# A change to a kernel

A Trainium2 kernel in Tile for eight cores. Each change is traced through the code before it is run; then its result is given, and at the end why.

## The inputs

From the reference program:

~~~python
D_MODEL = 1024
BATCH = 1
SEQ = 1024
DEPTH = 1
SSD_EXPAND = 2
SSD_D_INNER = SSD_EXPAND * D_MODEL
SSD_HEAD_DIM = 64
SSD_N_HEADS = SSD_D_INNER // SSD_HEAD_DIM
SSD_N_GROUPS = 4
SSD_HEADS_PER_GROUP = SSD_N_HEADS // SSD_N_GROUPS
SSD_D_STATE = 128
SSD_CONV_WIDTH = 4
SSD_CHUNK = 128
SSD_CONV_DIM = SSD_D_INNER + 2 * SSD_N_GROUPS * SSD_D_STATE
DT_MIN = 1e-3
DT_MAX = 1e-1
SC_WIDTH = D_MODEL
SC_CONV_WIDTH = 3
N_BRANCHES = 2
D_FF = 2816
FFN_CONV_WIDTH = 3
EPS = 1e-6
IN_SPLIT_SIZES = (SSD_D_INNER, SSD_CONV_DIM, SSD_N_HEADS,
                  SC_WIDTH, SC_WIDTH, SC_WIDTH, N_BRANCHES * D_MODEL)
D_IN_PROJ = sum(IN_SPLIT_SIZES)
kernel_name = "hybrid_ssd_shortconv_adaln_block"
~~~

The reference program's inputs, by name, type and shape, before any split over the cores:

~~~text
x: bfloat16 [1, 1024, 1024]
c: bfloat16 [1, 1024]
ada_w: bfloat16 [1, 1024, 6144]
ada_b: bfloat16 [1, 6144]
mix_pre_g: bfloat16 [1, 1024]
mix_post_g: bfloat16 [1, 1024]
w_in: bfloat16 [1, 1024, 10272]
ssd_conv_w: bfloat16 [1, 4, 3072]
ssd_conv_b: bfloat16 [1, 3072]
ssd_dt_bias: bfloat16 [1, 32]
ssd_a_log: bfloat16 [1, 32]
ssd_d: bfloat16 [1, 32]
ssd_norm_g: bfloat16 [1, 2048]
w_ssd_out: bfloat16 [1, 2048, 1024]
sc_conv_w: bfloat16 [1, 3, 1024]
w_sc_out: bfloat16 [1, 1024, 1024]
w_o: bfloat16 [1, 1024, 1024]
ffn_pre_g: bfloat16 [1, 1024]
ffn_post_g: bfloat16 [1, 1024]
w_up: bfloat16 [1, 1024, 5632]
ffn_conv_w: bfloat16 [1, 3, 5632]
ffn_conv_b: bfloat16 [1, 5632]
w_down: bfloat16 [1, 2816, 1024]
~~~

## The kernel

This version passes the check below. Lines that stand in the diff are not repeated here, as marked.

~~~python
import concourse.bass as bass
import concourse.tile as tile
from concourse import mybir
from contextlib import ExitStack
G = [list(range(8))]
BF = mybir.dt.bfloat16
F32 = mybir.dt.float32
AL = mybir.AluOpType
AF = mybir.ActivationFunctionType
MESH = ("core_a", "core_b", "hbm")
EPS = 1e-6
SYNC = mybir.DependencyInfo(mybir.DependencyClass.Sync, mybir.DependencyReason.DATA)
def input_shard_spec():
    return {"ada_w": (None, MESH, None), "c": (None, MESH)}
def kernel(tc, ins, outs):
    with ExitStack() as st:
        _body(tc, ins, outs, st)
def _body(tc, ins, outs, st):
    nc = tc.nc
# ... lines 20 to 25 stand in the diff
            inc = cc.remote_dma_broadcast_einops(dst, src, remote_sem=cc.sems[0], **{kind: pat})
            cc.wait_inc(cc.sems[0], inc, acquire=[dst])
    x_in, w_in = ins["x"][0], ins["w_in"][0]
    loads = []
    def load(out, in_, depth=4):
        d = nc.sync.dma_start(out=out, in_=in_)
        if len(loads) >= depth:
            tc.add_manual_dep(d.ins, loads[-depth].ins.name, SYNC, reason="bounded load queue")
        loads.append(d)
# ... lines 35 to 41 stand in the diff
    def mm():
        return psm.tile([128, 512], F32, name="mm")
    OB, OC, OX, OZ, OSB, OSC, OSH, OG, OD = 0, 128, 256, 512, 768, 896, 1024, 1152, 1408
# ... lines 45 to 53 stand in the diff
    load(adaw[:, 0:1024], ins["ada_w"][0, :, 0:1024])
    load(adaw[:, 1024:2048], ins["ada_w"][0, :, 1024:2048])
    rows = ea.tile([96, 128], BF, name="rows")
    rowS = ea.tile([5, 512], BF, name="rowS")
    rowC = ea.tile([3, 128], BF, name="rowC")
    rowF = ea.tile([4, 704], BF, name="rowF")
    r8 = lambda ap: ap.rearrange("(a p) -> a p", p=128)
    nc.scalar.dma_start(out=rows[0:48, :], in_=r8(ins["ada_b"][0]))
    nc.scalar.dma_start(out=rows[48:56, :], in_=r8(ins["mix_pre_g"][0]))
    ident = pers.tile([128, 128], BF, name="ident")
    ones = pers.tile([128, 128], BF, name="ones")
    tri = pers.tile([128, 128], BF, name="tri")
    slow = pers.tile([128, 128], BF, name="slow")
    pair = pers.tile([128, 128], F32, name="pair")
    mh = pers.tile([128, 4], F32, name="mh")
    nc.vector.memset(ones[:], 1.0)
    nc.vector.memset(mh[:], -0.5)
    nc.gpsimd.affine_select(out=ident[:], in_=ones[:], compare_op=AL.is_equal, fill=0.0, base=0,
                            pattern=[[-1, 128]], channel_multiplier=1)
    xts = []
    for t in range(8):
        xt = ea.tile([128, 1024], BF, name="xt%d" % t)
        load(xt[:], x_in[t * 128:(t + 1) * 128, :])
        xts.append(xt)
    wso = pers.tile([128, 16, 1024], BF, name="wso")
    wup = pers.tile([128, 8, 704], BF, name="wup")
    prmG = pers.tile([128, 96], F32, name="prmG")
    prmS = pers.tile([128, 4, 5], F32, name="prmS")
    prmC = pers.tile([128, 3], F32, name="prmC")
    prmF = pers.tile([128, 6, 4], F32, name="prmF")
    mod = pers.tile([128, 48], F32, name="mod")
    a1 = pers.tile([128, 8], F32, name="a1")
    a2 = pers.tile([128, 8], F32, name="a2")
    xres = pers.tile([128, 2, 512], BF, name="xres")
    gb1 = pers.tile([128, 512], BF, name="gb1")
    gb2 = pers.tile([128, 512], BF, name="gb2")
    grecv = pers.tile([128, 8, 2, 256], BF, name="grecv")
    screcv = [pers.tile([128, 8, 64], BF, name="screcv%d" % h) for h in range(2)]
    yrecv = [pers.tile([128, 8, 2, 64], BF, name="yrecv%d" % h) for h in range(2)]
    x1 = [pers.tile([128, 512], F32, name="x1_%d" % h) for h in range(2)]
    win = s1.tile([128, 8, 1412], BF, name="win")
    hT = s1.tile([128, 8, 1024], BF, name="hT")
    dtb = s1.tile([128, 4], BF, name="dtb")
    alog = s1.tile([128, 4], BF, name="alog")
    dcol0 = s1.tile([128, 2], BF, name="dcol0")
# ... lines 99 to 141 stand in the diff
    nc.vector.tensor_scalar(cf[:], cf[:], 0.5, 0.5, op0=AL.mult, op1=AL.add)
    nc.vector.tensor_tensor(cs[:], cf[:], cc_[:], op=AL.mult)
    def modpart(lo, hi):
        n = hi - lo
        mp = psf.tile([128, 32], F32, name="psc")
        for j in range(n):
            nc.tensor.matmul(mp[:, j:j + 1], adaw[:, (lo + j) * 128:(lo + j + 1) * 128], cs[:], start=True, stop=True)
        src = ea.tile([128, n], F32, name="msrc%d" % lo)
        dst = ea.tile([128, 8, n], F32, name="mdst%d" % lo)
        nc.vector.tensor_copy(src[:], mp[:, 0:n])
        exchange(dst[:], src[:], "repeat", "R p f -> S p R f")
        return dst
    def modsum(dst, lo, hi):
        nc.vector.tensor_reduce(mod[:, lo:hi], dst[:].rearrange("p r n -> p n r"), axis=mybir.AxisListType.X, op=AL.add)
        nc.vector.tensor_tensor(mod[:, lo:hi], mod[:, lo:hi], prmG[:, lo:hi], op=AL.add)
    m0 = modpart(0, 16)
    prt = psf.tile([128, 96], BF, name="tr")
# ... lines 159 to 207 stand in the diff
    state = s1.tile([128, 256], F32, name="state")
    cols = (OX, OX + 128, OB, OC)
    yT = [s1.tile([128, 2, 512], BF, name="yT%d" % h) for h in range(2)]
    scs = [s1.tile([128, 512], BF, name="scs%d" % h) for h in range(2)]
    chp = s1.tile([128, 2 + 1024], BF, name="chp")
    nc.gpsimd.memset(chp[:, 0:2], 0.0)
    def proj(col, n):
        p = mm()
        for k in range(8):
            nc.tensor.matmul(p[:], win[:, k, col:col + 128], hT[:, k, n * 512:(n + 1) * 512], start=(k == 0), stop=(k == 7))
        return p
    def xbc_part(i, n):
        p = proj(cols[i], n)
        o = 4 + n * 512
        nc.scalar.copy(upre[:, i, o:o + 512], p[:])
        acc = tmp.tile([128, 512], BF, name="cacc")
        nc.scalar.activation(acc[:], p[:], AF.Identity, scale=prmS[:, i, 3:4], bias=prmS[:, i, 4:5])
        for k in range(3):
            t2 = tmp.tile([128, 512], BF, name="ct")
            s = 3 - k
            nc.vector.tensor_scalar(t2[:], upre[:, i, o - s:o - s + 512], prmS[:, i, k:k + 1], None, op0=AL.mult)
            nc.vector.tensor_tensor(acc[:], acc[:], t2[:], op=AL.add)
        th = tmp.tile([128, 512], BF, name="th")
        nc.scalar.activation(th[:], acc[:], AF.Tanh)
        nc.vector.scalar_tensor_tensor(xbc[:, i, n * 512:(n + 1) * 512], th[:], 1.0, acc[:], op0=AL.add, op1=AL.mult)
    zs = {}
    def z_part(j, n):
        p = proj(OZ + j * 128, n)
        th = tmp.tile([128, 512], BF, name="th")
        nc.scalar.activation(th[:], p[:], AF.Tanh, scale=0.5)
        if j == 0:
            zs[n] = s1.tile([128, 2, 512], BF, name="zs")
        nc.vector.scalar_tensor_tensor(zs[n][:, j], th[:], 1.0, p[:], op0=AL.add, op1=AL.mult)
    def sc_part(n):
# ... lines 242 to 247 stand in the diff
        acc = tmp.tile([128, 512], BF, name="cacc")
        nc.vector.tensor_scalar(acc[:], chp[:, o:o + 512], prmC[:, 2:3], None, op0=AL.mult)
        for k in range(2):
            t2 = tmp.tile([128, 512], BF, name="ct")
# ... lines 252 to 257 stand in the diff
    gts = ea.tile([64, 2, 8, 256], BF, name="gts")
    dtx = s1.tile([128, 8, 4], F32, name="dtx")
    def gates(c):
        pg = mm()
        for k in range(8):
            nc.tensor.matmul(pg[:, 0:260], hT[:, k, c * 128:(c + 1) * 128], win[:, k, OG:OG + 260], start=(k == 0), stop=(k == 7))
        for b in range(2):
# ... lines 265 to 271 stand in the diff
        dtxf = dtx[:].rearrange("p c h -> p (c h)")
        nc.vector.tensor_scalar(ab[:], dtxf, -1.0, None, op0=AL.mult)
        nc.vector.tensor_tensor(ab[:], ab[:], dtxf, op=AL.max)
        nc.scalar.activation(e1[:], ab[:], AF.Exp, scale=-1.0)
# ... lines 276 to 282 stand in the diff
                                aex[:].unsqueeze(1).to_broadcast([128, 8, 4]), op=AL.mult)
        adtb = s1.tile([128, 32], BF, name="adtb")
        nc.vector.tensor_copy(adtb[:], adt[:])
        pd = psf.tile([128, 64], F32, name="psc")
        nc.tensor.matmul(pd[:, 0:32], slow[:], adtb[:], start=True, stop=True)
        nc.tensor.matmul(pd[:, 32:64], ones[:], adtb[:], start=True, stop=True)
# ... lines 289 to 340 stand in the diff
                for h in range(4):
                    hs = slice(h * 64, (h + 1) * 64)
                    nc.vector.scalar_tensor_tensor(state[:, hs], state[:, hs], dec[:, 32 + c * 4 + h:33 + c * 4 + h],
                                                   pst[:, hs], op0=AL.mult, op1=AL.add)
            stbs[c + 1] = tmp.tile([128, 256], BF, name="stb")
            nc.gpsimd.tensor_copy(stbs[c + 1][:], state[:])
        yd = tmp.tile([128, 2, 128], BF, name="yd")
        for j in range(2):
            nc.vector.scalar_tensor_tensor(yd[:, j], xbc[:, j, cs_], dcol[:, j:j + 1], py[:, j], op0=AL.mult, op1=AL.add)
        nc.vector.tensor_tensor(yT[n][:, :, ls], yd[:], zs[n][:, :, ls], op=AL.mult)
        if i4 == 3:
            exchange(yrecv[n][:], yT[n][:].rearrange("p c (s t) -> p c s t", s=8), "rearrange", "R p c S t -> S p R c t")
    def pairsum(s, name):
        p = psf.tile([128, 1], F32, name="psc")
        nc.tensor.matmul(p[:], pair[:], s[:], start=True, stop=True)
        r = L.tile([128, 1], F32, name=name)
        nc.vector.tensor_scalar(r[:], p[:], EPS, None, op0=AL.add)
        nc.gpsimd.tensor_tensor(r[:], r[:], mh[:, 0:1], op=AL.pow)
        return r
    r4 = lambda ap: ap.rearrange("p (r f) -> p r f", f=128)
    def s4_sc(th):
        p = mm()
        for r in range(8):
            for d in range(2):
                nc.tensor.matmul(p[d * 64:(d + 1) * 64, :], screcv[th][:, r], wsc[:, r, d * 512:(d + 1) * 512], start=(r == 0), stop=(r == 7))
        ysc = L.tile([128, 512], BF, name="ysc")
        nc.vector.scalar_tensor_tensor(r4(ysc[:]), grecv[:, 0:4, th, 128:256], 1.0, r4(p[:]), op0=AL.add, op1=AL.mult)
        return ysc
    def s4(th, ysc):
        yf = yrecv[th][:].rearrange("p r c t -> p (r c) t")
        sq = L.tile([128, 16, 64], BF, name="sq4")
        yg = L.tile([128, 16, 64], BF, name="yg")
        nc.scalar.activation(sq[:, 0:8], yf[:, 0:8], AF.Square)
        nc.vector.tensor_tensor(sq[:, 8:16], yf[:, 8:16], yf[:, 8:16], op=AL.mult)
# ... lines 375 to 380 stand in the diff
                for d in range(2):
                    nc.tensor.matmul(pq[d * 64:(d + 1) * 64, g:g + 1], sq[:, g * 4 + k], ones[:, 0:1], start=(k == 0), stop=(k == 3))
        rg = L.tile([128, 4], F32, name="rg")
        nc.vector.tensor_scalar(rg[:], pq[:], 1.0 / 512, EPS, op0=AL.mult, op1=AL.add)
# ... lines 385 to 390 stand in the diff
                    nc.tensor.matmul(p[d * 64:(d + 1) * 64, :], yg[:, g * 4 + k], wso[:, g * 4 + k, d * 512:(d + 1) * 512],
                                     start=(k == 0), stop=(k == 3))
            if g == 0:
                nc.scalar.activation(acc[:], p[:], AF.Copy, scale=rg[:, 0:1])
            else:
                nc.vector.scalar_tensor_tensor(acc[:], p[:], rg[:, g:g + 1], acc[:], op0=AL.mult, op1=AL.add)
# ... lines 397 to 407 stand in the diff
                nc.tensor.matmul(pm[d * 64:(d + 1) * 64, :], mixT[:, k % 4, (k // 4) * 64:(k // 4) * 64 + 64],
                                 wo[:, k, d * 512:(d + 1) * 512], start=(k == 0), stop=(k == 7))
# ... lines 410 to 424 stand in the diff
        h2s = L.tile([128, 8, 64], BF, name="h2s")
        for j in range(4):
            for d in range(2):
                kk = d * 4 + j
                o, i_ = h2s[:, kk], pt[:, j, d * 64:(d + 1) * 64]
                if d == 0:
                    nc.scalar.activation(o, i_, AF.Identity, scale=a2[:, kk:kk + 1], bias=mod[:, 24 + kk:25 + kk])
# ... lines 432 to 462 stand in the diff
    for i, (o, n) in enumerate(((0, 128), (128, 128), (256, 96), (352, 128), (480, 128), (608, 96))):
        small_params(prmF[0:n, i, :], rowF, o, n, 4)
    es.close()
    L = open_(sb("mid", reuse_waits="tile"))
    wsc = L.tile([128, 8, 1024], BF, name="wsc")
    wo = L.tile([128, 8, 1024], BF, name="wo")
# ... lines 469 to 494 stand in the diff
    wd = ff.tile([128, 2, 8, 1024], BF, name="wd")
    ups = [[ff.tile([128, 2 + 1024], BF, name="up%d%d" % (v, j)) for j in range(3)] for v in range(2)]
    h2[1] = ff.tile([128, 8, 8, 64], BF, name="h2_1")
    for v in range(2):
        for j in range(3):
            nc.gpsimd.memset(ups[v][j][:, 0:2], 0.0)
    JN = ((0, 128), (1, 128), (2, 96))
# ... lines 502 to 516 stand in the diff
            ac = ft.tile([128, 512], BF, name="ac%d" % v)
            p = mm()
            for k in range(8):
                nc.tensor.matmul(p[0:n, :], wup[:, k, col:col + n], h2[th][:, k].rearrange("p r t -> p (r t)"),
                                 start=(k == 0), stop=(k == 7))
            nc.scalar.copy(up[0:n, 2 + o:2 + o + 512], p[0:n, :])
            nc.scalar.activation(ac[0:n, :], p[0:n, :], AF.Identity, scale=prmF[0:n, pi, 2:3], bias=prmF[0:n, pi, 3:4])
            for k in range(2):
                t2 = ft.tile([128, 512], BF, name="ft2")
                nc.vector.tensor_scalar(t2[0:n, :], up[0:n, o + k:o + k + 512], prmF[0:n, pi, k:k + 1], None, op0=AL.mult)
                nc.vector.tensor_tensor(ac[0:n, :], ac[0:n, :], t2[0:n, :], op=AL.add)
            if v == 0:
                sg = ft.tile([128, 512], BF, name="sg")
                nc.scalar.activation(sg[0:n, :], ac[0:n, :], AF.Silu)
        dst = fA[:, j] if j < 2 else fB[0:n, :]
        nc.vector.tensor_tensor(dst, sg[0:n, :], ac[0:n, :], op=AL.mult)
        if j == 1:
# ... lines 534 to 565 stand in the diff
~~~

## The check

Each version is built for the chip and then run in the instruction-level simulator with its race detector on. The run must end, and the outputs must be finite and agree with the reference within bounds. A version can fail by a data race, a semaphore race, a deadlock, NaN or inf, wrong values, a read of memory that it has not written, or a refusal by the build. The simulator fills memory that was never written with NaN and refuses most reads of bytes that still belong to an earlier tile. Tile gives a tile its slot at its first write; tiles of one tag take their slots in the order in which the code first writes them, while other ready work may be reordered; a deadlock over slots is found when the kernel is built.

## Change 1, to the kernel above

~~~diff
--- before.py
+++ after.py
@@ -20,6 +20,8 @@
     pid = nc.partition_id()
     ds = bass.ds
     nstream = [0]
+    open_ = st.enter_context
+    open_(tc.manual_schedule(engines={mybir.EngineType.PE}))
     def exchange(dst, src, kind, pat):
         nstream[0] += 1
         with tc.collective(replica_groups=G, shared_outs=[dst], sems=1, stream="x%d" % nstream[0]) as cc:
@@ -35,7 +37,6 @@
         return d
     kp = lambda ap: ap.rearrange("(k p) n -> p k n", p=128)
     sb = lambda name, bufs=1, side=None, **kw: tc.sbuf_pool(name=name, bufs=bufs, side=side, **kw)
-    open_ = st.enter_context
     pers = open_(sb("pers"))
     psm = open_(tc.psum_pool(name="psm", bufs=3))
     psf = open_(tc.psum_pool(name="psf", bufs=1))
@@ -45,9 +46,9 @@
     s1s = ExitStack()
     s1 = s1s.enter_context(sb("s1", side="right"))
     tmp = s1s.enter_context(sb("tmp", bufs=2, side="right"))
+    mvp = s1s.enter_context(sb("mvp", bufs=5, side="right"))
     es = ExitStack()
     ea = es.enter_context(sb("early"))
-    xp = es.enter_context(sb("xt", bufs=3))
     cc_ = ea.tile([128, 1], BF, name="cc_")
     nc.scalar.dma_start(out=cc_[:], in_=ins["c"].rearrange("o p -> p o"))
     adaw = ea.tile([128, 6144], BF, name="adaw")
@@ -99,43 +100,46 @@
     grp = (pid // 2) * 128
     g0 = 8224
     sd = lambda out, in_: nc.sync.dma_start(out=out, in_=in_)
+    keep = tc.keep_in_program_order
+    pd_ = lambda out, in_: keep(nc.gpsimd.dma_start(out=out, in_=in_))
     def wload(dst, off, n):
         for hk in range(2):
             load(win[:, hk * 4:hk * 4 + 4, dst:dst + n], kp(w_in[hk * 512:hk * 512 + 512, ds(off, n)]))
     scw, scb = ins["ssd_conv_w"][0], ins["ssd_conv_b"]
-    wload(OB, grp + 4096, 128)
+    load(win[:, :, OD:OD + 4], kp(w_in[:, ds(pid * 4 + 5120, 4)]))
+    sd(dtb[:], ins["ssd_dt_bias"][:, ds(pid * 4, 4)].to_broadcast([128, 4]))
+    wload(OG, pid * 128 + g0, 128)
+    wload(OG + 128, pid * 128 + g0 + 1024, 128)
+    sd(alog[:], ins["ssd_a_log"][:, ds(pid * 4, 4)].to_broadcast([128, 4]))
+    wload(OC, grp + 4608, 128)
     for dst, off, n in ((256, grp + 2048, 128), (384, grp + 2560, 128), (0, pid * 256, 256)):
         sd(rowS[0:4, dst:dst + n], scw[:, ds(off, n)])
         sd(rowS[4:5, dst:dst + n], scb[:, ds(off, n)])
-    wload(OC, grp + 4608, 128)
+    wload(OB, grp + 4096, 128)
     wload(OX, pid * 256 + 2048, 256)
-    load(win[:, :, OD:OD + 4], kp(w_in[:, ds(pid * 4 + 5120, 4)]))
-    sd(dtb[:], ins["ssd_dt_bias"][:, ds(pid * 4, 4)].to_broadcast([128, 4]))
-    sd(alog[:], ins["ssd_a_log"][:, ds(pid * 4, 4)].to_broadcast([128, 4]))
-    wload(OG, pid * 128 + g0, 128)
-    wload(OG + 128, pid * 128 + g0 + 1024, 128)
     wload(OZ, pid * 256, 256)
-    for i in range(2):
-        for j in range(2):
-            sd(dcol0[i * 64:(i + 1) * 64, j:j + 1], ins["ssd_d"][:, ds(pid * 4 + 2 * j + i, 1)].to_broadcast([64, 1]))
     wload(OSC, pid * 128 + 6176, 128)
     wload(OSH, pid * 128 + 7200, 128)
     wload(OSB, pid * 128 + 5152, 128)
-    sd(rowC[:], ins["sc_conv_w"][0][:, ds(pid * 128, 128)])
     for i in range(4):
         load(adaw[:, 2048 + i * 1024:3072 + i * 1024], ins["ada_w"][0, :, 2048 + i * 1024:3072 + i * 1024])
-    sd(rows[56:64, :], r8(ins["ffn_pre_g"][0]))
-    sd(rows[64:72, :], r8(ins["mix_post_g"][0]))
-    sd(rows[72:80, :], r8(ins["ffn_post_g"][0]))
-    sd(rows[80:96, :], r8(ins["ssd_norm_g"][0]))
-    for dst, off in ((0, pid * 352), (352, pid * 352 + 2816)):
-        sd(rowF[0:3, dst:dst + 352], ins["ffn_conv_w"][0][:, ds(off, 352)])
-        sd(rowF[3:4, dst:dst + 352], ins["ffn_conv_b"][:, ds(off, 352)])
     for k in range(16):
         load(wso[:, k], ins["w_ssd_out"][0][k * 128:(k + 1) * 128, :])
-    for h in range(2):
-        for d in range(2):
-            sd(xres[d * 64:(d + 1) * 64, h, :], x_in[ds(pid * 64 + h * 512, 64), d * 512:(d + 1) * 512])
+    def pool_loads():
+        for i in range(2):
+            for j in range(2):
+                pd_(dcol0[i * 64:(i + 1) * 64, j:j + 1], ins["ssd_d"][:, ds(pid * 4 + 2 * j + i, 1)].to_broadcast([64, 1]))
+        pd_(rows[56:64, :], r8(ins["ffn_pre_g"][0]))
+        pd_(rows[64:72, :], r8(ins["mix_post_g"][0]))
+        pd_(rows[72:80, :], r8(ins["ffn_post_g"][0]))
+        pd_(rows[80:96, :], r8(ins["ssd_norm_g"][0]))
+        pd_(rowC[:], ins["sc_conv_w"][0][:, ds(pid * 128, 128)])
+        for dst, off in ((0, pid * 352), (352, pid * 352 + 2816)):
+            pd_(rowF[0:3, dst:dst + 352], ins["ffn_conv_w"][0][:, ds(off, 352)])
+            pd_(rowF[3:4, dst:dst + 352], ins["ffn_conv_b"][:, ds(off, 352)])
+        for h in range(2):
+            for d in range(2):
+                pd_(xres[d * 64:(d + 1) * 64, h, :], x_in[ds(pid * 64 + h * 512, 64), d * 512:(d + 1) * 512])
     cf = ea.tile([128, 1], F32, name="cf")
     cs = ea.tile([128, 1], BF, name="cs")
     nc.scalar.activation(cf[:], cc_[:], AF.Tanh, scale=0.5)
@@ -159,49 +163,46 @@
     nc.tensor.transpose(prt[:, 0:56], rows[0:56, :], ident[0:56, 0:56])
     nc.vector.tensor_copy(prmG[:, 0:56], prt[:, 0:56])
     dgs = []
+    sqs = {e: ea.tile([128, 1024], BF, name="sq" + e) for e in "ad"}
     for t in range(8):
         xt = xts[t]
-        sq = xp.tile([128, 1024], BF, name="sq")
-        ss = xp.tile([128, 1], F32, name="ss")
+        ss = ea.tile([128, 1], F32, name="ss%d" % t)
         if t not in (1, 4, 6):
-            nc.scalar.activation(sq[:], xt[:], AF.Square, scale=1.0 / 32, accum_out=ss[:])
+            nc.scalar.activation(sqs["a"][:], xt[:], AF.Square, scale=1.0 / 32, accum_out=ss[:])
         else:
-            nc.vector.scalar_tensor_tensor(sq[:], xt[:], 1.0 / 1024, xt[:], op0=AL.mult, op1=AL.mult, accum_out=ss[:])
+            nc.vector.scalar_tensor_tensor(sqs["d"][:], xt[:], 1.0 / 1024, xt[:], op0=AL.mult, op1=AL.mult, accum_out=ss[:])
         nc.vector.tensor_scalar(ss[:], ss[:], EPS, None, op0=AL.add)
         nc.gpsimd.tensor_tensor(ss[:], ss[:], mh[:, 0:1], op=AL.pow)
         dgt = ea.tile([128, 128], BF, name="dgt%d" % t)
         nc.vector.tensor_scalar(dgt[:], ident[:], ss[:], None, op0=AL.mult)
         dgs.append(dgt)
-    modsum(m0, 0, 16)
-    nc.vector.scalar_tensor_tensor(a1[:], mod[:, 8:16], 1.0, prmG[:, 48:56], op0=AL.add, op1=AL.mult)
-    for hf in range(2):
-        for kk in range(8):
-            pt = mm()
-            for t in range(4):
-                nc.tensor.matmul(pt[:, t * 128:(t + 1) * 128], xts[hf * 4 + t][:, kk * 128:(kk + 1) * 128], dgs[hf * 4 + t][:],
-                                 start=True, stop=True)
-            dsth = hT[:, kk, hf * 512:(hf + 1) * 512]
-            if kk % 2 == 0:
-                nc.scalar.activation(dsth, pt[:], AF.Identity, scale=a1[:, kk:kk + 1], bias=mod[:, kk:kk + 1])
-            else:
-                nc.vector.tensor_scalar(dsth, pt[:], a1[:, kk:kk + 1], mod[:, kk:kk + 1], op0=AL.mult, op1=AL.add)
-    nc.gpsimd.affine_select(out=tri[:], in_=ones[:], compare_op=AL.is_ge, fill=0.0, base=0,
-                            pattern=[[1, 128]], channel_multiplier=-1)
+        if t == 3:
+            modsum(m0, 0, 16)
+            nc.vector.scalar_tensor_tensor(a1[:], mod[:, 8:16], 1.0, prmG[:, 48:56], op0=AL.add, op1=AL.mult)
+    def hpart(hf, kk):
+        i = (hf * 8 + kk) % 6
+        pt = mm() if i % 2 == 0 else psf.tile([128, 512], F32, name=("pdf", "pea", "pyst")[i // 2])
+        for t in range(4):
+            nc.tensor.matmul(pt[:, t * 128:(t + 1) * 128], xts[hf * 4 + t][:, kk * 128:(kk + 1) * 128], dgs[hf * 4 + t][:],
+                             start=True, stop=True)
+        dsth = hT[:, kk, hf * 512:(hf + 1) * 512]
+        if kk % 2 == 0:
+            nc.scalar.activation(dsth, pt[:], AF.Identity, scale=a1[:, kk:kk + 1], bias=mod[:, kk:kk + 1])
+        else:
+            nc.vector.tensor_scalar(dsth, pt[:], a1[:, kk:kk + 1], mod[:, kk:kk + 1], op0=AL.mult, op1=AL.add)
+    keep(nc.gpsimd.affine_select(out=tri[:], in_=ones[:], compare_op=AL.is_ge, fill=0.0, base=0,
+                                 pattern=[[1, 128]], channel_multiplier=-1))
     nc.gpsimd.affine_select(out=slow[:], in_=ones[:], compare_op=AL.is_ge, fill=0.0, base=-1,
                             pattern=[[-1, 128]], channel_multiplier=1)
-    nc.gpsimd.memset(pair[:], 0.0)
+    keep(nc.gpsimd.memset(pair[:], 0.0))
     for b in (0, 64, -64):
         nc.gpsimd.affine_select(out=pair[:], in_=pair[:], compare_op=AL.not_equal, fill=1.0, base=b,
                                 pattern=[[-1, 128]], channel_multiplier=1)
+    pool_loads()
     def small_params(dst, src, o, n, r, scale=None):
         p = psf.tile([128, 8], BF, name="tr")
         nc.tensor.transpose(p[0:n, 0:r], src[:, o:o + n], ident[0:r, 0:r])
-        if scale is None:
-            nc.vector.tensor_copy(dst, p[0:n, 0:r])
-        else:
-            nc.vector.tensor_scalar(dst, p[0:n, 0:r], scale, None, op0=AL.mult)
-    for i in (2, 3, 0, 1):
-        small_params(prmS[:, i, :], rowS, i * 128, 128, 5, 0.5)
+        keep(nc.vector.tensor_scalar(dst, p[0:n, 0:r], scale or 1.0, None, op0=AL.mult))
     upre = s1.tile([128, 4, 4 + 1024], BF, name="upre")
     xbc = s1.tile([128, 4, 1024], BF, name="xbc")
     nc.gpsimd.memset(upre[:, :, 0:4], 0.0)
@@ -242,6 +243,7 @@
         p = proj(OSC, n)
         cb = tmp.tile([128, 512], BF, name="th")
         nc.scalar.copy(cb[:], p[:])
+        yield
         p = proj(OSH, n)
         o = 2 + n * 512
         nc.vector.tensor_tensor(chp[:, o:o + 512], cb[:], p[:], op=AL.mult)
@@ -252,6 +254,7 @@
             s = 2 - k
             nc.vector.tensor_scalar(t2[:], chp[:, o - s:o - s + 512], prmC[:, k:k + 1], None, op0=AL.mult)
             nc.vector.tensor_tensor(acc[:], acc[:], t2[:], op=AL.add)
+        yield
         p = proj(OSB, n)
         nc.vector.tensor_tensor(scs[n][:], acc[:], p[:], op=AL.mult)
         exchange(screcv[n][:], scs[n][:].rearrange("p (s t) -> p s t", s=8), "rearrange", "R p S t -> S p R t")
@@ -265,7 +268,7 @@
             nc.scalar.activation(gts[:, c // 4, 2 * (c % 4) + b], pg[b * 64:(b + 1) * 64, 0:256], AF.Tanh, scale=0.5)
         nc.vector.tensor_tensor(dtx[:, c], pg[:, 256:260], dtb[:], op=AL.add)
     w32 = lambda n: s1.tile([128, 32], F32, name=n)
-    dx, ab, e1, dt, adt, hdt, hdw = (w32(n) for n in ("dx", "ab", "e1", "dt", "adt", "hdt", "hdw"))
+    ab, e1, dt, adt, hdt, hdw = (w32(n) for n in ("ab", "e1", "dt", "adt", "hdt", "hdw"))
     dec = s1.tile([128, 64], F32, name="dec")
     dcol = s1.tile([128, 2], F32, name="dcol")
     def dt_chain():
@@ -276,7 +279,7 @@
         nc.scalar.activation(e1[:], e1[:], AF.Ln, bias=1.0)
         nc.vector.scalar_tensor_tensor(dt[:], dtxf, 0.0, e1[:], op0=AL.max, op1=AL.add)
         aex = s1.tile([128, 4], F32, name="aex")
-        nc.scalar.activation(aex[:], alog[:], AF.Exp)
+        keep(nc.scalar.activation(aex[:], alog[:], AF.Exp))
         nc.vector.tensor_scalar(aex[:], aex[:], -1.0, None, op0=AL.mult)
         dt3 = dt[:].rearrange("p (c h) -> p c h", h=4)
         nc.vector.tensor_tensor(adt[:].rearrange("p (c h) -> p c h", h=4), dt3,
@@ -289,52 +292,63 @@
         nc.scalar.activation(dec[:], pd[:], AF.Exp)
         nc.vector.tensor_scalar(hdt[:], dt[:], 0.5, None, op0=AL.mult)
         nc.vector.tensor_tensor(hdw[:], hdt[:], dec[:, 0:32], op=AL.mult)
-        nc.vector.tensor_scalar(dcol[:], dcol0[:], 0.5, None, op0=AL.mult)
-    stbs = {}
-    def chunk(c):
-        n, i4 = c // 4, c % 4
+        keep(nc.vector.tensor_scalar(dcol[:], dcol0[:], 0.5, None, op0=AL.mult))
+    stbs, pre = {}, {}
+    mvt = {}
+    def mvs():
+        for c in range(8):
+            mvt[c] = mvp.tile([128, 4, 128], BF, name="mv")
+            for h in range(4):
+                nc.gpsimd.tensor_scalar(mvt[c][:, h], tri[:], adt[:, c * 4 + h:c * 4 + h + 1], 1.0, op0=AL.mult, op1=AL.mult)
+    def cpre(c):
         cs_ = slice(c * 128, (c + 1) * 128)
-        ls = slice(i4 * 128, (i4 + 1) * 128)
         h4 = slice(c * 4, c * 4 + 4)
-        mv = tmp.tile([128, 4, 128], BF, name="mv")
-        for h in range(4):
-            nc.gpsimd.tensor_scalar(mv[:, h], tri[:], adt[:, c * 4 + h:c * 4 + h + 1], 1.0, op0=AL.mult, op1=AL.mult)
+        mv = mvt[c][:].rearrange("p h l -> p (h l)")
+        mT = tmp.tile([128, 4, 128], BF, name="mT")
         pdf = psf.tile([128, 512], F32, name="pdf")
-        pea = psf.tile([128, 512], F32, name="pea")
-        nc.tensor.matmul(pdf[:], slow[:], mv[:].rearrange("p h l -> p (h l)"), start=True, stop=True)
-        nc.tensor.matmul(pea[:], ones[:], mv[:].rearrange("p h l -> p (h l)"), start=True, stop=True)
-        mT = tmp.tile([128, 4, 128], BF, name="mT")
-        cea = tmp.tile([128, 4, 128], BF, name="cea")
+        nc.tensor.matmul(pdf[:], slow[:], mv, start=True, stop=True)
         nc.scalar.activation(mT[:].rearrange("p h l -> p (h l)"), pdf[:], AF.Exp)
-        if c > 0:
-            nc.scalar.activation(cea[:].rearrange("p h l -> p (h l)"), pea[:], AF.Exp)
         psc = psf.tile([128, 128], F32, name="psc")
         nc.tensor.matmul(psc[:], xbc[:, 2, cs_], xbc[:, 3, cs_], start=True, stop=True)
+        cea = None
+        if c > 0:
+            cea = tmp.tile([128, 4, 128], BF, name="cea")
+            pea = psf.tile([128, 512], F32, name="pea")
+            nc.tensor.matmul(pea[:], ones[:], mv, start=True, stop=True)
+            nc.scalar.activation(cea[:].rearrange("p h l -> p (h l)"), pea[:], AF.Exp)
         sm = tmp.tile([128, 128], BF, name="sm")
         nc.vector.tensor_tensor(sm[:], psc[:], tri[:], op=AL.mult)
         nc.vector.tensor_tensor(mT[:], mT[:], sm[:].unsqueeze(1).to_broadcast([128, 4, 128]), op=AL.mult)
         pt = psf.tile([128, 3, 128], BF, name="tr")
-        for i in range(3):
+        for i in (2, 0, 1):
             nc.tensor.transpose(pt[:, i], xbc[:, i, cs_], ident[:])
         xb = tmp.tile([128, 3, 128], BF, name="xb")
         nc.scalar.copy(xb[:], pt[:])
         xdt = tmp.tile([128, 4, 64], BF, name="xdt")
         xdw = tmp.tile([128, 4, 64], BF, name="xdw")
         xh = xb[:, 0:2].rearrange("p a (b c) -> p (a b) c", c=64)
+        if c < 7:
+            nc.gpsimd.tensor_tensor(xdw[:], xh, hdw[:, h4].unsqueeze(2).to_broadcast([128, 4, 64]), op=AL.mult)
         nc.gpsimd.tensor_tensor(xdt[:], xh, hdt[:, h4].unsqueeze(2).to_broadcast([128, 4, 64]), op=AL.mult)
-        nc.gpsimd.tensor_tensor(xdw[:], xh, hdw[:, h4].unsqueeze(2).to_broadcast([128, 4, 64]), op=AL.mult)
+        if c > 0:
+            nc.vector.tensor_tensor(cea[:], cea[:], xbc[:, 3, cs_].unsqueeze(1).to_broadcast([128, 4, 128]), op=AL.mult)
+        pre[c] = (mT, cea, xb, xdt, xdw)
+    def cpost(c):
+        n, i4 = c // 4, c % 4
+        cs_ = slice(c * 128, (c + 1) * 128)
+        ls = slice(i4 * 128, (i4 + 1) * 128)
+        mT, cea, xb, xdt, xdw = pre.pop(c)
         pyst = psf.tile([128, 512], F32, name="pyst")
         py = pyst[:, 0:256].rearrange("p (a b) -> p a b", a=2)
         pst = pyst[:, 256:512]
-        if c > 0:
-            nc.vector.tensor_tensor(cea[:], cea[:], xbc[:, 3, cs_].unsqueeze(1).to_broadcast([128, 4, 128]), op=AL.mult)
+        if c < 7:
+            nc.tensor.matmul(pst, xb[:, 2], xdw[:].rearrange("p h c -> p (h c)"), start=True, stop=True)
         for h in range(4):
             o = py[(h % 2) * 64:(h % 2) * 64 + 64, h // 2]
             nc.tensor.matmul(o, xdt[:, h], mT[:, h], start=True, stop=(c == 0))
             if c > 0:
                 nc.tensor.matmul(o, stbs[c][:, h * 64:(h + 1) * 64], cea[:, h], start=False, stop=True)
         if c < 7:
-            nc.tensor.matmul(pst, xb[:, 2], xdw[:].rearrange("p h c -> p (h c)"), start=True, stop=True)
             if c == 0:
                 nc.vector.tensor_copy(state[:], pst)
             else:
@@ -375,6 +389,7 @@
         for g in range(4):
             nc.vector.tensor_tensor(yg[:, g * 4:g * 4 + 4], yf[:, g * 4:g * 4 + 4],
                                     prmG[:, 80 + g * 4:84 + g * 4].unsqueeze(2).to_broadcast([128, 4, 64]), op=AL.mult)
+        yield
         pq = psf.tile([128, 4], F32, name="psc")
         for g in range(4):
             for k in range(4):
@@ -385,6 +400,7 @@
         nc.gpsimd.tensor_tensor(rg[:], rg[:], mh[:, 0:4], op=AL.pow)
         acc = L.tile([128, 512], F32, name="acc")
         for g in range(4):
+            yield
             p = mm()
             for k in range(4):
                 for d in range(2):
@@ -397,11 +413,13 @@
         mix = L.tile([128, 512], BF, name="mix")
         nc.vector.scalar_tensor_tensor(r4(mix[:]), grecv[:, 0:4, th, 0:128], 1.0, r4(acc[:]), op0=AL.add, op1=AL.mult)
         nc.vector.tensor_tensor(mix[:], mix[:], ysc[:], op=AL.add)
+        yield
         pt = psf.tile([128, 4, 128], BF, name="tr")
         for j in range(4):
             nc.tensor.transpose(pt[:, j], mix[:, j * 128:(j + 1) * 128], ident[:])
         mixT = L.tile([128, 4, 128], BF, name="mixT")
         nc.scalar.copy(mixT[:], pt[:])
+        yield
         pm = mm()
         for k in range(8):
             for d in range(2):
@@ -410,15 +428,18 @@
         s2 = L.tile([128, 1], F32, name="s2")
         junk = L.tile([128, 512], BF, name="junk")
         nc.scalar.activation(junk[:], pm[:], AF.Square, scale=0.5 / 32, accum_out=s2[:])
+        yield
         r2 = pairsum(s2, "r2")
         s3 = L.tile([128, 1], F32, name="s3")
         nc.vector.scalar_tensor_tensor(x1[th][:], pm[:], r2[:], gb1[:], op0=AL.mult, op1=AL.mult)
         nc.vector.tensor_tensor(x1[th][:], x1[th][:], xres[:, th], op=AL.add)
         junk = L.tile([128, 512], BF, name="junk")
         nc.scalar.activation(junk[:], x1[th][:], AF.Square, scale=1.0 / 32, accum_out=s3[:])
+        yield
         r3 = pairsum(s3, "r3")
         xn = L.tile([128, 512], BF, name="mix")
         nc.vector.tensor_scalar(xn[:], x1[th][:], r3[:], None, op0=AL.mult)
+        yield
         pt = psf.tile([128, 4, 128], BF, name="tr")
         for j in range(4):
             nc.tensor.transpose(pt[:, j], xn[:, j * 128:(j + 1) * 128], ident[:])
@@ -432,31 +453,51 @@
                 else:
                     nc.vector.tensor_scalar(o, i_, a2[:, kk:kk + 1], mod[:, 24 + kk:25 + kk], op0=AL.mult, op1=AL.add)
         exchange(h2[th][:], h2s[:], "repeat", "R p a b -> S p a R b")
-    for i in (2, 3, 0, 1):
+    for kk in range(8):
+        hpart(0, kk)
+    for c in range(4):
+        hpart(1, 2 * c)
+        hpart(1, 2 * c + 1)
+        gates(c)
+    for c in range(4, 8):
+        gates(c)
+    for i in (3, 2, 0, 1):
+        small_params(prmS[:, i, :], rowS, i * 128, 128, 5, 0.5)
+    exchange(grecv[0:64], gts[:], "rearrange", "R p h S f -> S p R h f")
+    xbc_part(3, 0)
+    dt_chain()
+    mvs()
+    for i in (2, 0, 1):
         xbc_part(i, 0)
-    for c in range(8):
-        gates(c)
-    exchange(grecv[0:64], gts[:], "rearrange", "R p h S f -> S p R h f")
-    dt_chain()
+    m1 = modpart(16, 48)
     z_part(0, 0)
     z_part(1, 0)
-    m1 = modpart(16, 48)
+    cpre(0)
+    sc = sc_part(0)
+    next(sc)
+    cpre(1)
+    cpost(0)
+    next(sc)
     prt = psf.tile([128, 96], BF, name="tr")
     nc.tensor.transpose(prt[:], rows[:], ident[0:96, 0:96])
-    nc.vector.tensor_copy(prmG[:, 56:96], prt[:, 56:96])
+    keep(nc.vector.tensor_copy(prmG[:, 56:96], prt[:, 56:96]))
     small_params(prmC[:], rowC, 0, 128, 3)
-    for c in range(2):
-        chunk(c)
+    cpre(2)
+    cpost(1)
+    for _ in sc:
+        pass
     modsum(m1, 16, 48)
     nc.vector.scalar_tensor_tensor(a2[:], mod[:, 32:40], 1.0, prmG[:, 56:64], op0=AL.add, op1=AL.mult)
     gv = ea.tile([128, 16], F32, name="gv")
     nc.vector.scalar_tensor_tensor(gv[:, 0:8], mod[:, 16:24], 0.5, prmG[:, 64:72], op0=AL.mult, op1=AL.mult)
     nc.vector.tensor_tensor(gv[:, 8:16], mod[:, 40:48], prmG[:, 72:80], op=AL.mult)
+    cpre(3)
+    cpost(2)
     for i, gb in enumerate((gb1, gb2)):
         pb = mm()
         for kk in range(8):
             d, k = kk // 4, kk % 4
-            dg = ea.tile([128, 128], BF, name="dgb%d" % (kk % 4))
+            dg = ea.tile([128, 128], BF, name="dgb%d" % kk)
             nc.vector.tensor_scalar(dg[:], ident[:], gv[:, i * 8 + kk:i * 8 + kk + 1], None, op0=AL.mult)
             nc.tensor.matmul(pb[d * 64:(d + 1) * 64, k * 128:(k + 1) * 128], ones[:, 0:64], dg[:], start=True, stop=True)
         nc.scalar.copy(gb[:], pb[:])
@@ -469,26 +510,46 @@
     h2 = [L.tile([128, 8, 8, 64], BF, name="h2_0"), None]
     for k in range(8):
         load(wsc[:, k], ins["w_sc_out"][0][k * 128:(k + 1) * 128, :])
+    keep(sd(grecv[64:128, 0:4], grecv[0:64, 4:8]))
     for k in range(8):
         load(wo[:, k], ins["w_o"][0][k * 128:(k + 1) * 128, :])
-    sd(grecv[64:128, 0:4], grecv[0:64, 4:8])
     for dst, off in ((0, pid * 352), (352, pid * 352 + 2816)):
         for q in range(4):
             load(wup[:, 2 * q:2 * q + 2, dst:dst + 352], kp(ins["w_up"][0][q * 256:q * 256 + 256, ds(off, 352)]))
-    for c in range(2, 4):
-        chunk(c)
-    sc_part(0)
-    for i in (2, 3, 0, 1):
-        xbc_part(i, 1)
+    xbc_part(3, 1)
+    cpost(3)
+    xbc_part(2, 1)
+    xbc_part(0, 1)
+    xbc_part(1, 1)
     ysc0 = s4_sc(0)
-    s4(0, ysc0)
+    m = s4(0, ysc0)
+    next(m)
+    next(m)
+    cpre(4)
+    next(m)
+    next(m)
     z_part(0, 1)
+    cpre(5)
+    cpost(4)
+    next(m)
+    next(m)
     z_part(1, 1)
-    for c in (4, 5):
-        chunk(c)
-    sc_part(1)
-    for c in (6, 7):
-        chunk(c)
+    next(m)
+    sc = sc_part(1)
+    next(sc)
+    next(m)
+    cpre(6)
+    cpost(5)
+    next(sc)
+    next(m)
+    cpre(7)
+    cpost(6)
+    for _ in sc:
+        pass
+    next(m)
+    for _ in m:
+        pass
+    cpost(7)
     s1s.close()
     ff = open_(sb("ffn", side="right", reuse_waits="tile"))
     ft = open_(sb("ft", bufs=2, side="right", reuse_waits="tile"))
@@ -502,15 +563,15 @@
     for j in range(2):
         for r in range(8):
             load(wd[:, j, r], ins["w_down"][0][r * 352 + j * 128:r * 352 + j * 128 + 128, :], depth=2)
-    ysc1 = s4_sc(1)
-    s4(1, ysc1)
-    for r in range(8):
-        load(wso[0:96, r], ins["w_down"][0][r * 352 + 256:r * 352 + 352, :], depth=2)
     frA = [ff.tile([128, 8, 2, 64], BF, name="frA%d" % t) for t in range(2)]
     frB = [ff.tile([128, 8, 64], BF, name="frB%d" % t) for t in range(2)]
-    def ffn_up(th, fA, fB, j, n):
+    def ffn_up(th, j):
+        n = JN[j][1]
+        fA, fB = fAs[th], fBs[th]
         o = th * 512
         for v in range(2):
+            if v:
+                yield
             col = v * 352 + j * 128
             pi = v * 3 + j
             up = ups[v][j]
@@ -534,32 +595,69 @@
             exchange(frA[th][:], fA[:].rearrange("p c (s t) -> p c s t", s=8), "rearrange", "R p c S t -> S p R c t")
         if j == 2:
             exchange(frB[th][0:96], fB[0:96].rearrange("p (s t) -> p s t", s=8), "rearrange", "R p S t -> S p R t")
-    def down(th):
-        po = psf.tile([128, 512], F32, name=("pdf", "pea")[th])
-        for j, n in JN:
+    pos = {}
+    def down(th, js):
+        if 0 in js:
+            pos[th] = psf.tile([128, 512], F32, name=("pdf", "pea")[th])
+        po = pos[th]
+        for j in js:
             for r in range(8):
                 lh = frA[th][:, r, j] if j < 2 else frB[th][0:96, r]
                 for d in range(2):
                     rh = wd[:, j, r, d * 512:(d + 1) * 512] if j < 2 else wso[0:96, r, d * 512:(d + 1) * 512]
                     nc.tensor.matmul(po[d * 64:(d + 1) * 64, :], lh, rh, start=(j == 0 and r == 0), stop=(j == 2 and r == 7))
+    def final(th):
+        po = pos[th]
         s5 = L.tile([128, 1], F32, name="s2")
         junk = L.tile([128, 512], BF, name="junk")
         nc.scalar.activation(junk[:], po[:], AF.Square, scale=1.0 / 32, accum_out=s5[:])
+        yield
         r5 = pairsum(s5, "r2")
         t5 = L.tile([128, 512], F32, name="acc")
-        ob = L.tile([128, 512], BF, name="ob%d" % th)
+        ob = L.tile([128, 512], BF, name="mix")
         nc.vector.scalar_tensor_tensor(t5[:], po[:], r5[:], gb2[:], op0=AL.mult, op1=AL.mult)
         nc.vector.tensor_tensor(ob[:], t5[:], x1[th][:], op=AL.add)
         oall = wso[:, 8 + 4 * th:12 + 4 * th].rearrange("p a (b f) -> p (a b) f", f=512)
         exchange(oall, ob[:], "repeat", "R p f -> S p R f")
         for d in range(2):
-            (nc.sync, nc.scalar)[d].dma_start(
-                out=outs[0][0][th * 512:(th + 1) * 512, d * 512:(d + 1) * 512].rearrange("(r t) f -> t r f", t=64),
-                in_=oall[d * 64:(d + 1) * 64])
-    for th in range(2):
-        fA = ff.tile([128, 2, 512], BF, name="fA%d" % th)
-        fB = ff.tile([128, 512], BF, name="fB%d" % th)
-        for j, n in JN:
-            ffn_up(th, fA, fB, j, n)
-    down(0)
-    down(1)
+            sd(outs[0][0][th * 512:(th + 1) * 512, d * 512:(d + 1) * 512].rearrange("(r t) f -> t r f", t=64),
+               oall[d * 64:(d + 1) * 64])
+    def run(g):
+        for _ in g:
+            pass
+    fAs = [ff.tile([128, 2, 512], BF, name="fA%d" % t) for t in range(2)]
+    fBs = [ff.tile([128, 512], BF, name="fB%d" % t) for t in range(2)]
+    ysc1 = s4_sc(1)
+    m = s4(1, ysc1)
+    next(m)
+    run(ffn_up(0, 0))
+    for _ in range(5):
+        next(m)
+    u = ffn_up(0, 1)
+    next(u)
+    next(m)
+    run(u)
+    next(m)
+    for r in range(8):
+        load(wso[0:96, r], ins["w_down"][0][r * 352 + 256:r * 352 + 352, :], depth=2)
+    u = ffn_up(0, 2)
+    next(u)
+    next(m)
+    run(u)
+    next(m)
+    run(m)
+    down(0, (0, 1))
+    run(ffn_up(1, 0))
+    down(0, (2,))
+    f0 = final(0)
+    next(f0)
+    u = ffn_up(1, 1)
+    next(u)
+    run(f0)
+    run(u)
+    run(ffn_up(1, 2))
+    down(1, (0, 1))
+    down(1, (2,))
+    f1 = final(1)
+    next(f1)
+    run(f1)
~~~

### Trace

1. Hunks in the diff's order.
 - 20: PE gets `tc.manual_schedule`; `open_` moves up.
 - 45: new pool `mvp` (bufs 5); pool `xt` goes.
 - 99: the `win`, `rowS`, `dtb`, `alog` loads are reordered; small loads move to the Pool queue in `pool_loads()`, in kept order.
 - 159: `sq` becomes two fixed tiles; `ss` is one tile per t; `modsum(m0)` runs at t == 3; `hpart` rotates over `mm`, `pdf`, `pea`, `pyst`; `small_params` always uses `tensor_scalar`.
 - 242, 252: `sc_part` becomes a generator.
 - 265 to 289: `dx` goes; two instructions are kept; `chunk` splits into `mvs`, `cpre`, `cpost`.
 - 375 to 424: `s4` becomes a generator.
 - 432 to 469: new main order, `dgb` gets 8 tags, the `grecv` copy moves up.
 - 502 onward: `ffn_up`, `down` and `final` are split; `ob` takes the tag `mix`.

2. PSUM banks. `psm` has 3 slots of `mm`; `psf` has the tags `psc`, `tr`, `pdf`, `pea`, `pyst`: 3 + 5 = 8 banks of 2 KiB. `hpart` with i = 0..5 gives mm, pdf, mm, pea, mm, pyst. Each tile is [128,512] F32 = 2048 B, one bank. Each is read once, by ScalarE or VectorE, and released. No ninth bank arises.

3. Do the gates read a complete `hT`? `hpart(0, 0..7)` fills columns 0 to 511 first. Then trip c issues `hpart(1, 2c)`, `hpart(1, 2c+1)`, `gates(c)`; for c = 0..3 the gates read columns c*128, at most 511. `gates(4..7)` come after `hpart(1,7)`. The writers precede the readers.

4. Are the parameters written before use? `prmS` is made by `small_params(... (3,2,0,1))` before `xbc_part(3, 0)`. `prmC` is made before the third `sc` stage of group 0, but its use needs care: `prmC[:, 2:3]` is read in the stage after the first `yield`, that is, at the second `next(sc)`. The order printed is `cpost(0)`, `next(sc)`, then the `prt` transpose, then `small_params(prmC[:], rowC, 0, 128, 3)`. The stage after the first `yield` is:
 `p = proj(OSH, n)` ... `nc.vector.tensor_scalar(acc[:], chp[:, o:o + 512], prmC[:, 2:3], None, op0=AL.mult)`.
 So `prmC`, a `pers` tile of one buffer, is read by this statement before any line writes it. In the earlier version `small_params(prmC...)` preceded `sc_part(0)`. Tile follows the order of the code for dependencies, so the later write is ordered after this read and does not supply it. This reads memory that no instruction has written.

5. Can another writer supply `prmC`? The printed lines that name it are its allocation, the `small_params` call and the reads at `prmC[:, 2:3]` and `prmC[:, k:k + 1]`. The left-out lines 252 to 257 are in the diff and show only the second read. No earlier writer is printed.

6. The `zs` order for n = 1. `z_part(0, 1)` allocates `zs[1]` and writes `zs[n][:, 0]`. Then come `cpre(5)` and `cpost(4)`. In `cpost(4)`, n = 1, i4 = 0, and `nc.vector.tensor_tensor(yT[n][:, :, ls], yd[:], zs[n][:, :, ls], op=AL.mult)` reads both j = 0 and j = 1 at columns 0 to 127. `z_part(1, 1)`, the only writer of `zs[1][:, 1]`, is issued two `next(m)` calls later. The tag `zs` in `s1` has one buffer, so those bytes last held `zs[0]`. For n = 0 both parts come before `cpost(0)`, so that half is whole. The second half is a second read of bytes that the new tile has never written. It depends on no schedule, since the later write is ordered behind the read.

7. Could slot waits deadlock before that? `mvs` writes eight `mv` tiles into five slots: mv[5] waits for chunk 0's matmuls, mv[7] for chunk 2's. Chunk 0 and 1 need Pool's `xdw` and `xdt`, which stand later in the code, but Pool is not in the manual schedule and these are not kept, so they may pass. `tmp` tags hold two chunks: `cpre(c+1)` before `cpost(c)` keeps two of `mT`, `cea`, `xb`, `xdt`, `xdw`. `cpre(2)` follows `cpost(0)`. No cycle shows.

8. PE order over `mm`: `pm` stays live from its matmuls until the `x1` statement, one of three slots, while `proj` tiles rotate through the other two. `psc` and `tr` tiles are each read by the statement after their matmuls, with no other user of the tag between. This closes.

9. Does accumulation survive the split? `cpost` puts `pst` in columns 256 to 511 first with `start=True`, then `py`. The Trainium skill's PSUM page says `first_mm` clears the bits of the whole bank over the written quadrants, not data. `pst` is one complete matmul, so losing its bits costs nothing. Within `py`, each head's pair runs start then accumulate before the next head starts, so this is sound.

10. The tail. For s4(1), one `next` and five more reach the `yield` after `mix`, past all reads of `wso`; two further ones precede the `wso[0:96, r]` loads. `final(0)` uses `mix` for `ob` after `run(m)`. `pos[0]` is in `pdf`, `pos[1]` in `pea`, both free by then.

11. Operands. `tensor_scalar` with 1.0 from PSUM on VectorE is legal. The moved Pool DMAs target SBUF. `mvp` adds 5 × 1024 B against 2 × 1024 B removed from `tmp`, and the early pool loses `xt`; the growth is small.

12. Ranking. Two reads come before their only writers: `prmC` in the second stage of `sc_part(0)`, met first, and `zs[1][:, 1]` in `cpost(4)`. Both hold on every schedule, because Tile orders the later write after the read. The memory is unwritten or an earlier tile's, so the forecast is a refused or NaN-filled read, classed as a read of memory never written.

Verdict before the run: it reads memory that it has not written, or goes out of bounds (chance of passing: 3 in 100).

### Result

The version read memory that it had not written, or went out of bounds.

~~~text
concourse.bass_interp.WorkerFailure: Worker process crashed during simulation: 1 (exit code 1), 2 (exit code 1), 3 (exit code 1), 5 (exit code 1), 6 (exit code 1), 7 (exit code 1), 8 (exit code 1)
Worker 1 raised RuntimeError: Attempt to read data for sbuf tensor prmC_164 (id: 30) accessed memory that's uninitialized
(The other workers' errors are in this exception's `raised`, and on stderr.)
~~~

## Trying a fix

Step 4 found it: tensor `prmC_164`, uninitialized on worker 1, is `prmC`, read at the second `next(sc)` before `small_params(prmC[:], rowC, 0, 128, 3)`. Step 6 names the same slip for `zs[1][:, 1]`. Each writer has to precede its reader in the code.

~~~diff
--- before.py
+++ after.py
@@ -478,9 +478,9 @@
     cpre(1)
     cpost(0)
-    next(sc)
     prt = psf.tile([128, 96], BF, name="tr")
     nc.tensor.transpose(prt[:], rows[:], ident[0:96, 0:96])
     keep(nc.vector.tensor_copy(prmG[:, 56:96], prt[:, 56:96]))
     small_params(prmC[:], rowC, 0, 128, 3)
+    next(sc)
     cpre(2)
     cpost(1)
@@ -531,8 +531,8 @@
     z_part(0, 1)
     cpre(5)
+    z_part(1, 1)
     cpost(4)
     next(m)
     next(m)
-    z_part(1, 1)
     next(m)
     sc = sc_part(1)
~~~

`prmC` is now written before the second stage of `sc_part(0)`, and both halves of `zs[1]` before `cpost(4)`. No tile is added. Two `z_part` calls now run closer together, but tag `th` has two slots and each `mm` tile is read at once; `pm` is not live there. The left risk is a race elsewhere in the new fixed PE order that the early stop hid; none was found in the printed lines. Chance of passing: 80 in 100.

The patched version passed the check.

The pass bears out that both reads now follow their writers; the patched version was not run on a chip. The patch cures the `prmC` fault. The move of `z_part(1, 1)` was not tested alone. What is given up is some interleaving: the second stage of `sc_part(0)` now follows the `prt` transpose, and three `next(m)` calls run in a row after `cpost(4)`. Moving the `prmC` call up, ahead of `sc = sc_part(0)`, is another place to mend.

## Why change 1 failed

The rule comes from the code and from Tile's tracking in program order: a write coded after a read is ordered behind it, so it cannot feed it. Before the change, `small_params` for `prmC` stood ahead of the whole of `sc_part(0)`.

A chip would be harmed too: by the code's order, the convolution of group 0 would multiply by whatever bytes the slot held, and no check stops it there (not run).

The trace in hindsight. The forecast was right, and step 4 decided it.

Step 8 is false in "each read by the statement after their matmuls": in `cpre` for c > 0 the `pea` tile, its matmul and an `Exp` stand between the `psc` matmul and `sm`. Its conclusion survives.

Step 11 is false in "the early pool loses `xt`": `xt` was a separate pool, and `early` itself gains two `sq` tiles of 2048 B per partition, eight `ss` tiles and four more `dgb` tiles.

Step 6's second fault stands in the failing code: `cpost(4)` reads both halves of `zs[1]` before `z_part(1, 1)` writes one of them. The patched version lacks it. The failing run stopped earlier, so no run showed that fault itself.

To carry over. When straight-line stages are split into generators and interleaved, list for every stage the tiles it reads and find their writer above the exact `next` or plain call that runs it.
